# A change to a kernel

A Trainium2 kernel in raw Bass. Each change is traced through the code before it is run; then its result is given, and at the end why.

## The inputs

From the reference program:

~~~python
D_MODEL = 1024
BATCH = 1
SEQ = 256
DEPTH = 2
N_HEADS = 16
QK_NOPE_DIM = 64
QK_ROPE_DIM = 32
QK_DIM = QK_NOPE_DIM + QK_ROPE_DIM
V_HEAD_DIM = 64
Q_LORA_RANK = 384
KV_LORA_RANK = 256
ROPE_THETA = 10000.0
Q_BLOCK = 128
HYENA_WIDTH = 1024
HYENA_ORDER = 2
SHORT_CONV_WIDTH = 3
FILTER_EMB_DIM = 33
FILTER_HIDDEN = 64
DECAY_TARGET = 1e-2
FAST_DECAY_PCT = 0.3
SLOW_DECAY_PCT = 1.5
N_EXPERTS = 16
EC_CAPACITY_FACTOR = 2
EXPERT_FF = 1408
N_BRANCHES = 2
RMS_EPS = 1e-6
COL_Q = 0
COL_KV = COL_Q + Q_LORA_RANK
COL_KROPE = COL_KV + KV_LORA_RANK
COL_HYENA = COL_KROPE + QK_ROPE_DIM
COL_GATE = COL_HYENA + (HYENA_ORDER + 1) * HYENA_WIDTH
IN_COLS = COL_GATE + N_BRANCHES * D_MODEL
kernel_name = "hybrid_mla_hyena_ec_moe_encoder"
~~~

The reference program's inputs, by name, type and shape:

~~~text
x: float32 [1, 256, 1024]
norm1_w: float32 [2, 1024]
w_in: float32 [2, 1024, 5792]
q_a_norm_w: float32 [2, 384]
w_q_b: float32 [2, 384, 1536]
kv_a_norm_w: float32 [2, 256]
w_kv_b: float32 [2, 256, 2048]
q_norm_w: float32 [2, 96]
k_norm_w: float32 [2, 96]
short_conv_w: float32 [2, 3, 3072]
short_conv_b: float32 [2, 3072]
filt_w1: float32 [2, 33, 64]
filt_b1: float32 [2, 64]
filt_freq1: float32 [2, 64]
filt_w2: float32 [2, 64, 64]
filt_b2: float32 [2, 64]
filt_freq2: float32 [2, 64]
filt_w3: float32 [2, 64, 2048]
filt_skip: float32 [2, 2, 1024]
w_attn_branch: float32 [2, 1024, 1024]
w_hyena_branch: float32 [2, 1024, 1024]
w_out: float32 [2, 1024, 1024]
norm2_w: float32 [2, 1024]
router_w: float32 [2, 1024, 16]
expert_w_gate: float32 [2, 16, 1024, 1408]
expert_w_up: float32 [2, 16, 1024, 1408]
expert_w_down: float32 [2, 16, 1408, 1024]
~~~

## The kernel

This version passes the check below. Parts that the changes do not touch are left out, as marked.

~~~python
from contextlib import ExitStack
import concourse.bass as bass
from concourse import mybir
F32 = mybir.dt.float32
ALU = mybir.AluOpType
ACT = mybir.ActivationFunctionType
AX = mybir.AxisListType
ds = bass.ds
P = 128
D, S, DEPTH = 1024, 256, 2
SB, DB = S // P, D // P
NH, NOPE, ROPE, VD = 16, 64, 32, 64
QK = NOPE + ROPE
HALF = ROPE // 2
QR, KVR = 384, 256
LAT = QR + ROPE + KVR
QB, KVB = QR // P, KVR // P
E, FF = 16, 1408
CAP = 2 * S // E
GROUP = P // CAP
NG = E // GROUP
CT = P // CAP
FB = 3
FT = FB * P
NF_TILES = FF // P
TILES = [[FB * j + b for j in range(CT) if FB * j + b < NF_TILES] for b in range(FB)]
QW = [min(FT, FF - FT * j) for j in range(CT)]
ROWS_LAST = CAP * len(TILES[FB - 1])
NF = 384
HW = 512
EPS = 1e-6
FREE = 1
X_FREE = 3
UNIT = DB * 512
NU, RING, RING_UNITS = 17, 5, 14
SLOT_AT = (0, 4096, 9984, 14080, 18176)
SLOT = DB * FF
M1AT = 8192
M2AT = M1AT + DB * LAT
IA = 6
UP_TAIL = IA - (DB - IA)
A_COLS = IA * FF
GBU = 2 * SLOT - A_COLS
SPARE = NF_TILES * D + A_COLS - 12 * 1024 - DB * S - 3072 + 1280
def unit_slot(n):
    return (n + 4) % RING
def uT_block(b):
    return b // 4 % 3 * DB + b // 12 * 4 + b % 4
UNITS_IN_SLOT = [sum(unit_slot(n) == s for n in range(RING_UNITS)) for s in range(RING)]
C_ID = 0
C_COS = P
C_SIN = C_COS + SB * HALF
C_IOTA = C_SIN + SB * HALF
C_ONES = C_IOTA + P
C_EPS = C_ONES + 1
C_SUM = C_EPS + 1
C_F = C_SUM + E
C_IF = C_F + NF
C_FEAT = C_IF + 4 * P
C_N = C_FEAT + S
NK = NF // 4
KSC = QR + KVR
TWO_PI = 6.283185307179586
TWO_PI_PARTS = (6.28125, 0.0019350051879882812, 3.0199159795074593e-07)
ROUND = 12582912.0
PI_BELOW = 3.1415925
V_N1, V_QA, V_KVA = 0, DB, DB + QB
V_CW = V_KVA + KVB
V_CB = V_CW + 3 * 24
V_SKIP = V_CB + 24
V_FB1 = V_SKIP + 16
V_N = V_FB1 + 4
W_N2, W_RT = 0, DB
EP = 32
W_N = DB + DB * EP
def build(nc, x, vecs, fvecs, qkw_in, consts_in, decay_in, w_lat, w_q_b, units_in,
          filt12, filt3, w_ga, w_gbu, w_down, out):
    with ExitStack() as ctx:
        def sb(name, cols):
            return ctx.enter_context(nc.sbuf_tensor(name, [P, cols], F32))
        def sem(name):
            return ctx.enter_context(nc.semaphore(name))
        ring = sb("ring", 2 * SLOT)
        region = sb("region", 12 * 1024 + SPARE + DB * S + 3072)
        R = region[:, 0:12 * 1024]
        aT_t = region[:, 12 * 1024 + SPARE:12 * 1024 + SPARE + DB * S]
        W = region[:, 12 * 1024 + SPARE + DB * S:12 * 1024 + SPARE + DB * S + 3072]
        xt = sb("x", SB * D)
        xnT_t = sb("xnT", DB * S)
        uT_t = sb("uT", 24 * S)
# ... lines 91 to 95 left out
        ps_t = ctx.enter_context(nc.psum_tensor("ps", [P, 8, 512], F32))
        def bank(b, n=512, off=0, rows=P, row0=0):
            return ps_t[row0:row0 + rows, b, off:off + n]
# ... lines 99 to 102 left out
        uT = uT_t[:, :].rearrange("p (c s) -> p c s", s=S)
        aT = aT_t[:, :].rearrange("p (i s) -> p i s", s=S)
# ... lines 105 to 116 left out
        spec = R[:, 0:8192].rearrange("p (n b c) -> p n b c", n=2, b=4)
        z_t = R[:, 8192:10240].rearrange("p (h b c) -> p h b c", h=2, b=SB)
        ab = R[0:NK, 10240:12288].rearrange("p (k c) -> p k c", k=4)
# ... lines 120 to 126 left out
        terms = W[0:NK, 0:2048].rearrange("p (k c) -> p k c", k=4)
        yf = region[0:NK, 12 * 1024:12 * 1024 + 2048].rearrange("p (k c) -> p k c", k=4)
# ... lines 129 to 169 left out
        pos_flat = uT_t[:, 5440:5440 + SB * E]
        sg = [ring[:, M1AT + i * 512:M1AT + (i + 1) * 512] for i in range(3)]
        sg += [region[:, 12 * 1024 + 2048 + i * 512:12 * 1024 + 2560 + i * 512] for i in range(3)]
        sg += [W[:, 2048 + i * 512:2560 + i * 512] for i in range(2)]
        m1 = ring[:, M1AT:M2AT].rearrange("p (i c) -> p i c", i=DB)
        m2 = ring[:, M2AT:M2AT + QB * NH * QK].rearrange("p (i c) -> p i c", i=QB)
        def unit(n):
            if n >= RING_UNITS:
                return R[:, (n - RING_UNITS) * UNIT:(n - RING_UNITS + 1) * UNIT]
            a = SLOT_AT[unit_slot(n)]
            return ring[:, a:a + UNIT]
        def unit8(n):
            return unit(n).rearrange("p (i c) -> p i c", i=DB)
        wkv = unit(0).rearrange("p (i c) -> p i c", i=KVB)
        wg_a = (ring[:, GBU:2 * SLOT], region[:, NF_TILES * D:NF_TILES * D + A_COLS])
        wg_b = ring[:, 0:SLOT - A_COLS]
        wg = [[a[:, i * FF:(i + 1) * FF] for i in range(IA)] + [wg_b[:, i * FF:(i + 1) * FF] for i in range(DB - IA)]
              for a in wg_a]
        wgbu = ring[:, 0:GBU]
        wu = [ring[:, SLOT - A_COLS + i * FF:SLOT - A_COLS + (i + 1) * FF] for i in range(DB)]
        wd = R[:, 0:NF_TILES * D].rearrange("p (r d) -> p r d", r=NF_TILES)
        names = """one_dve consts_in dft_in vec_in fvec_in qkw_in filt_in decay_in wqb_in wgbu_in wu_tail_in out_done
        norm1_rms r_dve r2_dve xT_psum xw_dve xw_act r_psum xnT_dve lat_psum lat_rms lat_ready latT_psum latT_dve latT_act
        filt_psum arg_dve sin_act q_psum q_act kv_psum kv_dve ksq_act qkss_dve qkrms_act qw_pool kw_pool rqk_dve qkr_pool qkw_scaled qk_ready
        proj_psum conv_act conv_dve
        qkT_psum qkT_act score_psum max_dve exp_act p_dve pT_psum pT_dve pv_psum oT_act
        f3_psum h_dve habs_act habs_pool dft_psum hsum_psum hodd_act spec_dve
        zT_psum z_act zf_psum odd_act b_dve b_pool prod_dve yf_dve y_psum post_dve
        gate_psum branch_psum sig_act merged_dve
        wout_psum xmid_dve norm2_rms xn2_act xn2T_psum xn2T_dve xn2T_act lgT_psum lgT_dve lg_psum lmax_dve lexp_act
        aff_dve affT_psum pos_dve pos_psum
        pick_dve xs_psum xs_dve gsel_dve gselT_psum gselT_act gate_a gate_done up_done sil_act hid_dve hT_psum hT_dve
        o_psum o_act o_dve y2_psum x_dve""".split()
        s = {n: sem(n) for n in names}
        x_in = [sem(f"x_in{t}") for t in range(SB)]
        wlat_in = [sem(f"wlat_in{k}") for k in range(2)]
        wd_in = [sem(f"wd_in{b}") for b in range(3)]
        wga_in = [sem(f"wga_in{i}") for i in range(2)]
        unit_in = [sem(f"unit_in{i}") for i in range(RING)]
        late_in = [sem(f"late_in{i}") for i in range(NU - RING_UNITS)]
        block = ctx.enter_context(nc.Block())
        @block.sync
        def _(sp):
            for L in range(DEPTH):
                def unit_is_used(n):
                    if n == 0:
                        sp.wait_ge(s["kv_psum"], (L + 1) * 8)
                    elif n < 7:
                        sp.wait_ge(s["proj_psum"], L * 24 + 4 * n)
                    elif n < 11:
                        sp.wait_ge(s["gate_psum"], L * 8 + (4 if n < 9 else 8))
                    elif n < 15:
                        sp.wait_ge(s["branch_psum"], L * 8 + (4 if n < 13 else 8))
                    else:
                        sp.wait_ge(s["wout_psum"], L * 4 + 2 * (n - 14))
                if L == 0:
                    for t in range(SB):
                        sp.dma_start(x3[:, t], x[0, t * P:(t + 1) * P]).then_inc(x_in[t], 16)
                else:
                    sp.wait_ge(s["post_dve"], L * 4 + FREE)
                    sp.dma_start(vec[:, :], vecs[L]).then_inc(s["vec_in"], 16)
                sp.wait_ge(s["up_done"], L * E + FREE)
                for k in range(2):
                    cols = slice(DB * LAT // 2 * k, DB * LAT // 2 * (k + 1))
# ... lines 234 to 238 left out
                if L == 0:
                    sp.dma_start(cst[:, C_F:C_N], consts_in[:, C_F:C_N]).then_inc(s["dft_in"], 16)
                sp.wait_ge(s["xs_dve"], L * NG + FREE)
                sp.dma_start(fvec[:, :], fvecs[L]).then_inc(s["fvec_in"], 16)
                def load_gate_a(e):
                    sp.dma_start(wg_a[e % 2], w_ga[L * E + e]).then_inc(wga_in[e % 2], 16)
                def load_gate_b_up(e):
                    sp.dma_start(wgbu, w_gbu[L * E + e]).then_inc(s["wgbu_in"], 16)
                def load_gate_b_up_first(k):
                    cols = (slice(0, SLOT_AT[2]), slice(SLOT_AT[2], GBU))[k]
                    sp.dma_start(wgbu[:, cols], w_gbu[L * E, :, cols]).then_inc(s["wgbu_in"], 16)
                def load_gate_b_up_last(e):
                    for cols, arrived in ((slice(0, A_COLS), "wgbu_in"), (slice(A_COLS, 2 * SLOT - A_COLS), "wu_tail_in")):
                        sp.dma_start(wgbu[:, cols], w_gbu[L * E + e, :, cols]).then_inc(s[arrived], 16)
                def load_down(e):
                    sp.dma_start(R[:, 0:NF_TILES * D], w_down[L * E + e]).then_inc(wd_in[0], 16)
                def load_down_block(e, b, arrived):
                    cols = slice(CT * D * b, CT * D * b + len(TILES[b]) * D)
                    sp.dma_start(R[:, cols], w_down[L * E + e, :, cols]).then_inc(arrived, 16)
                for n in range(2, RING_UNITS):
                    if n == 3:
                        sp.wait_ge(s["q_psum"], (L + 1) * 6)
                    if n >= RING:
                        unit_is_used(n - RING)
                    sp.dma_start(unit(n), units_in[L, n]).then_inc(unit_in[unit_slot(n)], 16)
                for k, (reader, count) in enumerate((("prod_dve", 2), ("prod_dve", 4), ("yf_dve", 4))):
                    sp.wait_ge(s[reader], L * 4 + count)
                    sp.dma_start(unit(RING_UNITS + k), units_in[L, RING_UNITS + k]).then_inc(late_in[k], 16)
                unit_is_used(9)
                unit_is_used(10)
                load_gate_a(0)
                unit_is_used(11)
                unit_is_used(12)
                sp.wait_ge(s["merged_dve"], L * 8 + 3)
                load_gate_b_up_first(0)
                unit_is_used(13)
                load_gate_b_up_first(1)
                for b in range(FB):
# ... lines 277 to 281 left out
                for e in range(1, E):
                    if e < E - 1:
                        sp.wait_ge(s["gate_a"], L * E + e)
                        load_gate_a(e + 1)
                    sp.wait_ge(s["up_done"], L * E + e + FREE)
                    (load_gate_b_up if e < E - 1 else load_gate_b_up_last)(e)
                    sp.wait_ge(s["o_psum"], L * E + e + FREE)
                    if e < E - 1:
                        load_down(e)
                    else:
                        for b in range(FB):
                            load_down_block(e, b, wd_in[b])
# ... lines 294 to 297 left out
        def _(pool):
            for L in range(DEPTH):
                pool.wait_ge(s["qkw_scaled"], L + 1)
                for b in range(SB):
                    pool.wait_ge(s["q_act"], L * 6 + 3 * (b + 1))
                    nc.gpsimd.tensor_tensor(
                        q4[:, b], q4[:, b], qkw[:, 0:QK].unsqueeze(1).to_broadcast([P, NH, QK]),
                        ALU.mult).then_inc(s["qw_pool"], 1)
                for b in range(SB):
                    pool.wait_ge(s["ksq_act"], L * 2 + b + 1)
                    nc.gpsimd.tensor_tensor(
                        k4[:, b, :, 0:NOPE], k4[:, b, :, 0:NOPE],
                        qkw[:, QK:QK + NOPE].unsqueeze(1).to_broadcast([P, NH, NOPE]),
                        ALU.mult).then_inc(s["kw_pool"], 1)
                pool.drain()
                pool.wait_ge(s["rqk_dve"], L + 1)
                nc.gpsimd.tensor_tensor(
                    q4[:, 1], q4[:, 1], rqk[:, NH:2 * NH].unsqueeze(2).to_broadcast([P, NH, QK]),
                    ALU.mult).then_inc(s["qkr_pool"], 1)
                nc.gpsimd.tensor_tensor(
                    k4[:, 1, :, 0:NOPE], k4[:, 1, :, 0:NOPE],
                    rqk[:, 3 * NH:4 * NH].unsqueeze(2).to_broadcast([P, NH, NOPE]),
                    ALU.mult).then_inc(s["qkr_pool"], 1)
                for it in range(4):
                    pool.wait_ge(s["habs_act"], L * 4 + it + 1)
                    nc.gpsimd.tensor_tensor(habs[:, 0:HW], habs[:, 0:HW], habs[:, HW:2 * HW],
                                            ALU.add).then_inc(s["habs_pool"], 1)
                for it in range(4):
                    n, c = it // 2, it % 2
                    hb = [spec[0:NK, n, 2 + f, c * HW:(c + 1) * HW] for f in range(2)]
                    for f in range(2):
                        pool.wait_ge(s["b_dve"], L * 8 + 2 * it + f + 1)
                        nc.gpsimd.tensor_tensor(terms[:, 2 + f], ab[:, 2 + f], hb[f], ALU.mult)
                        m = nc.gpsimd.tensor_tensor(ab[:, 2 + f], ab[:, 2 + f], hb[1 - f], ALU.mult)
                    m.then_inc(s["b_pool"], 1)
        @block.tensor
        def _(pe):
            mm = nc.tensor.matmul
            tp = nc.tensor.transpose
            def unit_arrived(L, n):
                if n >= RING_UNITS:
                    pe.wait_ge(late_in[n - RING_UNITS], 16 * (L + 1))
                else:
                    pe.wait_ge(unit_in[unit_slot(n)], 16 * (L * UNITS_IN_SLOT[unit_slot(n)] + n // RING + 1))
            for n in ("gate_done", "up_done", "o_psum"):
                pe.sem_inc(s[n], FREE)
            for L in range(DEPTH):
                pe.wait_ge(s["consts_in"], 16)
                for k in range(4):
                    t, c = k // 2, k % 2
                    if L == 0:
                        pe.wait_ge(x_in[t], 16)
                    else:
                        pe.wait_ge(s["x_dve"], L * E * 4 + X_FREE - 3 + k)
                    for i in range(4 * c, 4 * c + 4):
# ... lines 353 to 355 left out
                def xw_arrived(i):
                    if i == 4:
                        pe.wait_ge(s["xw_dve"], L + 1)
                    else:
                        pe.wait_ge(s["xw_act"], 3 * L + (1, 2, None, 3)[i // 2])
                for t in range(SB):
# ... lines 362 to 379 left out
                def next_block():
                    b = next(blocks)
                    n, j = 1 + b // 4, b % 4
                    if j == 0:
                        unit_arrived(L, n)
                    if b >= 2:
                        pe.wait_ge(s["conv_dve"], L * 24 + b - 1)
                    half_block(b, 0)
                    def rest():
                        half_block(b, 1).then_inc(s["proj_psum"], 1)
                    return rest
                def half_block(b, k):
                    n, j = 1 + b // 4, b % 4
                    for i in range(4 * k, 4 * k + 4):
                        m = mm(bank(b % 2, S), unit8(n)[:, i, j * P:(j + 1) * P], xnT[:, i],
                               start=i == 0, stop=i == DB - 1)
                    return m
# ... lines 397 to 412 left out
                for g in range(6):
# ... lines 414 to 420 left out
                    if g == 1:
                        pe.wait_ge(s["consts_in"], 16)
                        pe.wait_ge(s["sin_act"], 2 * L + 1)
                        mm(bank(7, S), w12[:, 64:64 + P], h1T, start=True, stop=True).then_inc(s["filt_psum"], 1)
                unit_arrived(L, 0)
                for g in range(8):
# ... lines 427 to 436 left out
                gates = iter([(i, g) for i in range(DB) for g in range(2)])
                def next_gates():
                    i, g = next(gates)
                    if i % 4 == 0:
                        n = 7 + 2 * (i // 4) + g
                        unit_arrived(L, n)
                    if i >= 2 and g == 0:
                        pe.wait_ge(s["sig_act"], L * 8 + i)
                    gate_product(i, g, bank(7 if i else 2, S, g * S))
                def gate_product(i, g, dst):
                    for k in range(DB):
                        m = mm(dst, unit8(7 + 2 * (i // 4) + g)[:, k, i % 4 * P:(i % 4 + 1) * P], xnT[:, k],
                               start=k == 0, stop=k == DB - 1)
                    if g == 1:
                        m.then_inc(s["gate_psum"], 1)
# ... lines 452 to 496 left out
                pe.wait_ge(s["oT_act"], (L + 1) * (NH // 2))
                def filter_time(it):
                    n, c = it // 2, it % 2
                    if it == 0:
                        pe.wait_ge(s["sin_act"], 2 * L + 2)
                    else:
                        pe.wait_ge(s["h_dve"], L * 4 + it)
                    for t in range(SB):
                        k = slice(64 * t, 64 * (t + 1))
                        m = mm(bank(t), h2T[k], w3[k, n * D + c * HW:n * D + (c + 1) * HW], start=True, stop=True)
                    m.then_inc(s["f3_psum"], 1)
                def basis(par, f):
                    a = C_F + (2 * par + f) * NK
                    return cst[:, a:a + NK]
                def filter_spectrum(it):
                    pe.wait_ge(s["h_dve"], L * 4 + it + 1)
                    for f in range(2):
                        if it >= 1:
                            pe.wait_ge(s["spec_dve"], L * 12 + 3 * (it - 1) + f + 1)
                        for par in range(2):
                            m = mm(bank(3 + 2 * f + par, rows=NK), basis(par, f), hflt[:, it % 2, par], start=True, stop=True)
                        m.then_inc(s["dft_psum"], 1)
                def filter_sum(it):
                    pe.wait_ge(s["habs_pool"], L * 4 + it + 1)
                    if it == 0:
                        pe.wait_ge(s["sig_act"], L * 8 + 1)
                    else:
                        pe.wait_ge(s["spec_dve"], L * 12 + 3 * it)
                    for j in range(4):
                        m = mm(bank(2, 1, j), habs[:, j * P:(j + 1) * P], ones, start=True, stop=True)
                    m.then_inc(s["hsum_psum"], 1)
                def z_transposed(it):
                    n, c = it // 2, it % 2
                    if it == 0:
                        pe.wait_ge(s["h_dve"], (L + 1) * 4)
                    if it >= 1:
                        pe.wait_ge(s["z_act"], L * 4 + it)
                    if it >= 2:
                        pe.wait_ge(s["b_dve"], L * 8 + 2 * it)
                        pe.wait_ge(s["post_dve"], L * 4 + it - 1 + FREE)
                    for par in range(2):
                        for j in range(4):
                            m = tp(bank(par, P, j * P), uT[:, 4 * c + j, par::2], ident)
                    m.then_inc(s["zT_psum"], 1)
                def to_spectrum(it):
                    n, c = it // 2, it % 2
                    pe.wait_ge(s["z_act"], L * 4 + max(it + 1, 2))
                    if it == 0:
                        pe.wait_ge(s["spec_dve"], (L + 1) * 12)
                    else:
                        pe.wait_ge(s["b_dve"], L * 8 + 2 * it)
                    for f in range(2):
                        for par in range(2):
                            m = mm(bank(2 * f + par, rows=NK), basis(par, f), z_t[:, c, par], start=True, stop=True)
                        m.then_inc(s["zf_psum"], 1)
                def from_spectrum(it):
                    pe.wait_ge(s["yf_dve"], L * 4 + it + 1)
                    if it >= 1:
                        pe.wait_ge(s["post_dve"], L * 4 + it - 1 + FREE + 1)
                    for j in range(4):
                        for par in range(2):
                            for f in range(2):
                                a = C_IF + (2 * par + f) * P
                                m = mm(bank(5 + j // 2, P, (j % 2) * S + par * P), yf[:, 2 * par + f, j * P:(j + 1) * P],
                                       cst[0:NK, a:a + P], start=f == 0, stop=f == 1)
                        if j % 2:
                            m.then_inc(s["y_psum"], 1)
                def more_gates(count):
                    for _ in range(count):
                        next_gates()
                filter_time(0)
                for it in range(4):
                    if it < 3:
                        filter_time(it + 1)
                    filter_spectrum(it)
                    if it < 3:
                        more_gates(1)
                    else:
                        z_transposed(0)
                    filter_sum(it)
                z_transposed(1)
                more_gates(1)
                to_spectrum(0)
                more_gates(2)
                to_spectrum(1)
                from_spectrum(0)
                more_gates(3)
                z_transposed(2)
                from_spectrum(1)
                to_spectrum(2)
                more_gates(1)
                z_transposed(3)
                to_spectrum(3)
                more_gates(1)
                from_spectrum(2)
                more_gates(3)
                from_spectrum(3)
                for i in range(DB):
                    c, j = i // 4, i % 4
                    for g in range(2):
                        n = 11 + 2 * c + g
                        if j == 0:
                            unit_arrived(L, n)
                        if g == 0 and i >= 2:
                            pe.wait_ge(s["merged_dve"], L * 8 + i - 1)
                        if g == 1 and i == 0:
                            pe.wait_ge(s["post_dve"], (L + 1) * 4 + FREE)
                        for k in range(DB):
                            m = mm(bank(2 * (i % 2) + 1, S, g * S), unit8(n)[:, k, j * P:(j + 1) * P],
                                   (uT if g else aT)[:, k], start=k == 0, stop=k == DB - 1)
                    m.then_inc(s["branch_psum"], 1)
                def x_transposed(c):
                    for t in range(SB):
                        pe.wait_ge(s["xmid_dve"], L * 4 + 2 * c + t + 1)
                        for b in (2 * c, 2 * c + 1):
                            for i in (2 * b, 2 * b + 1):
                                m = tp(bank(b, P, i % 2 * S + t * P), x3[:, t, i * P:(i + 1) * P], ident)
                            if t == 1:
                                m.then_inc(s["xn2T_psum"], 1)
                pe.wait_ge(s["merged_dve"], L * 8 + 7)
                for c in range(2):
                    n = 15 + c
                    unit_arrived(L, n)
                    for t in range(SB):
                        if c and t:
                            x_transposed(0)
                        for k in range(DB):
                            if c == 0 and t == 0 and k == DB - 1:
                                pe.wait_ge(s["merged_dve"], (L + 1) * 8)
                            m = mm(bank(4 + 2 * c + t), mT[:, k, t * P:(t + 1) * P], unit8(n)[:, k],
                                   start=k == 0, stop=k == DB - 1)
                        m.then_inc(s["wout_psum"], 1)
# ... lines 629 to 651 left out
                def group(g, last):
                    pe.wait_ge(s["pick_dve"], L * NG + g + 1)
                    pe.wait_ge(s["xn2_act"], L + 1)
                    pe.wait_ge(s["o_act"], L * E + g * GROUP + FREE)
                    pe.wait_ge(s["o_dve"], L * E + g * GROUP + FREE)
                    for i in range(DB):
                        for t in range(SB):
                            m = mm(bank(i // 4, P, (i % 4) * P), xn2[:, t, i * P:(i + 1) * P], pick[:, t],
                                   start=t == 0, stop=t == SB - 1)
                        if i % 4 == 3:
                            m.then_inc(s["xs_psum"], 1)
                    pe.wait_ge(s["xs_dve"], L * NG + g + 1 + FREE)
                    for q in range(GROUP):
                        e = g * GROUP + q
                        n = L * E + e
                        def product(b, w, i):
                            for j in range(CT):
                                m = mm(bank(b, QW[j], rows=CAP, row0=CAP * j), xs[:, i, q * CAP:(q + 1) * CAP],
                                       w[i][:, j * FT:j * FT + QW[j]], start=i == 0, stop=i == DB - 1)
                            return m
                        pe.wait_ge(wga_in[q % 2], 8 * L * E + 32 * g + 16 * (q // 2) + 16)
                        pe.wait_ge(s["sil_act"], n + FREE)
                        for i in range(IA):
                            m = product(2, wg[q % 2], i)
# ... lines 676 to 679 left out
                        m.then_inc(s["gate_done"], 1)
                        pe.wait_ge(s["hid_dve"], n + FREE)
                        for i in range(DB):
                            if last and q == GROUP - 1 and i == UP_TAIL:
# ... lines 684 to 689 left out
                        m.then_inc(s["gselT_psum"], 1)
                        pe.wait_ge(s["hid_dve"], n + 1 + FREE)
                        for b in range(FB):
                            r = CAP * len(TILES[b])
                            m = tp(bank(5, r, b * P), hid_e[0:r, b * P:(b + 1) * P], ident[0:r, 0:r])
                        m.then_inc(s["hT_psum"], 1)
                        pe.wait_ge(s["hT_dve"], n + 1)
                        pe.wait_ge(s["o_act"], n + FREE)
                        pe.wait_ge(s["o_dve"], n + FREE)
                        for b in range(FB):
                            if b == 0:
# ... lines 701 to 711 left out
                        for k in range(4):
                            t, c = k // 2, k % 2
                            if k == 0:
                                pe.wait_ge(s["o_act"], n + 1 + FREE)
                            if k == 1:
                                pe.wait_ge(s["o_dve"], n + 1 + FREE)
                            pe.wait_ge(s["x_dve"], n * 4 + max(k - 1, 0) + X_FREE)
                            mm(bank(6 + k % 2), gselT[:, t * P:(t + 1) * P], o_sb[:, c * 512:(c + 1) * 512],
# ... lines 720 to 724 left out
        def _(act):
            af = nc.scalar.activation
            def conv(L, b):
                ch = uT_block(b)
                act.wait_ge(s["proj_psum"], L * 24 + b + 1)
                af(uT[:, ch], bank(b % 2, S), ACT.Identity, bias=vec[:, V_CB + ch:V_CB + ch + 1],
                   scale=vec[:, V_CW + 24 + ch:V_CW + 25 + ch]).then_inc(s["conv_act"], 1)
            def load_sqrt_table():
                af(small[:, 339:340], small[:, 338:339], ACT.Sqrt)
# ... lines 734 to 739 left out
            for L in range(DEPTH):
                load_sqrt_table()
                def squares_of_x(t):
                    if L == 0:
                        act.wait_ge(x_in[t], 16)
                    else:
                        act.wait_ge(s["x_dve"], L * E * 4 + X_FREE - 2 + 2 * t)
                    af(W[:, t * D:(t + 1) * D], x3[:, t], ACT.Square, accum_out=n1[:, t:t + 1])
# ... lines 748 to 798 left out
                for h in range(NH + 1):
# ... lines 800 to 809 left out
                    if h >= 1 and h % 2 == 0:
                        g = h - 1
                        act.wait_ge(s["pv_psum"], L * (NH // 2) + g // 2 + 1)
                        af(aT[:, g // 2], bank(7, S), ACT.Copy).then_inc(s["oT_act"], 1)
                def sigmoids(i, dst, b):
                    act.wait_ge(s["gate_psum"], L * 8 + i + 1)
                    af(dst, bank(b), ACT.Sigmoid).then_inc(s["sig_act"], 1)
                sigmoids(0, sg[0], 2)
                def abs_h(it):
                    act.wait_ge(s["h_dve"], L * 4 + it + 1)
                    if it >= 1:
                        act.wait_ge(s["hsum_psum"], L * 4 + it)
                    af(habs, W[:, 1024 * (it % 2):1024 * (it % 2 + 1)], ACT.Abs).then_inc(s["habs_act"], 1)
                def z_out(it):
                    act.wait_ge(s["zT_psum"], L * 4 + it + 1)
                    for par in range(2):
                        m = af(z_t[:, it % 2, par], bank(par), ACT.Copy)
                    m.then_inc(s["z_act"], 1)
                def odd_filter(it):
                    n, c = it // 2, it % 2
                    for f in range(2):
                        act.wait_ge(s["dft_psum"], L * 8 + 2 * it + f + 1)
                        af(spec[0:NK, n, 2 + f, c * HW:(c + 1) * HW], bank(4 + 2 * f, rows=NK),
                           ACT.Copy).then_inc(s["hodd_act"], 1)
                def odd_z(it):
                    if it >= 1:
                        act.wait_ge(s["prod_dve"], L * 4 + it)
                    for f in range(2):
                        act.wait_ge(s["zf_psum"], L * 8 + 2 * it + f + 1)
                        af(ab[:, 2 + f], bank(2 * f + 1, rows=NK), ACT.Copy).then_inc(s["odd_act"], 1)
                abs_h(0)
                odd_filter(0)
                abs_h(1)
                odd_filter(1)
                sigmoids(1, sg[1], 7)
                abs_h(2)
                odd_filter(2)
                abs_h(3)
                odd_filter(3)
                z_out(0)
                z_out(1)
                sigmoids(2, sg[2], 7)
                odd_z(0)
                sigmoids(3, sg[3], 7)
                odd_z(1)
                sigmoids(4, sg[4], 7)
                z_out(2)
                odd_z(2)
                sigmoids(5, sg[5], 7)
                z_out(3)
                odd_z(3)
                for i in range(6, DB):
                    sigmoids(i, sg[i], 7)
                def squares(c):
                    act.wait_ge(s["xmid_dve"], L * 4 + 2 * c + 2)
                    for t in range(SB):
                        af(W[:, t * HW:(t + 1) * HW], x3[:, t, c * HW:(c + 1) * HW], ACT.Square,
                           accum_out=(n2, n2b)[c][:, t:t + 1])
                    act.drain()
                def scaled_copies(b):
                    act.wait_ge(s["xn2T_psum"], L * 4 + b + 1)
                    for i in (2 * b, 2 * b + 1):
                        m = af(aT[:, i], bank(b, S, (i % 2) * S), ACT.Copy, scale=fvec[:, W_N2 + i:W_N2 + i + 1])
                    m.then_inc(s["xn2T_act"], 1)
                load_sqrt_table()
# ... lines 875 to 891 left out
                with act.Fori(0, E) as e:
                    n = L * E + e
                    act.wait_ge(s["gate_done"], n + 1 + FREE)
                    act.wait_ge(s["hid_dve"], n + FREE)
                    af(sil[:, 0:2 * P], bank(2, 2 * P), ACT.Silu)
                    af(sil[0:ROWS_LAST, 2 * P:FT], bank(2, P, 2 * P, rows=ROWS_LAST),
                       ACT.Silu).then_inc(s["sil_act"], 1)
                    act.wait_ge(s["gselT_psum"], n + 1)
                    af(gselT, bank(4, S), ACT.Copy).then_inc(s["gselT_act"], 1)
                    act.wait_ge(s["o_psum"], n + 1 + FREE)
                    af(o_sb[:, 0:512], bank(0), ACT.Copy).then_inc(s["o_act"], 1)
        @block.vector
        def _(dve):
            tt, ts, stt = nc.vector.tensor_tensor, nc.vector.tensor_scalar, nc.vector.scalar_tensor_tensor
            recip, copy, reduce = nc.vector.reciprocal, nc.vector.tensor_copy, nc.vector.tensor_reduce
            def conv(L, b):
                ch = uT_block(b)
                dve.wait_ge(s["conv_act"], L * 24 + b + 1)
                pb = b % 2
                stt(uT[:, ch, 1:S], bank(pb, S - 1), vec[:, V_CW + ch:V_CW + ch + 1], uT[:, ch, 1:S],
                    ALU.mult, ALU.add)
                dve.drain()
                stt(uT[:, ch, 0:S - 1], bank(pb, S - 1, 1), vec[:, V_CW + 48 + ch:V_CW + 49 + ch],
                    uT[:, ch, 0:S - 1], ALU.mult, ALU.add).then_inc(s["conv_dve"], 1)
            def sine_argument(L, k):
                dve.wait_ge(s["filt_psum"], 2 * L + k + 1)
# ... lines 918 to 931 left out
            def rope(T, A, B, cos, sin, swap=None):
                tt(A, T, cos, ALU.mult)
                tt(B[:, :, 0], T[:, :, 1], sin, ALU.mult)
                tt(B[:, :, 1], T[:, :, 0], sin, ALU.mult)
                dve.drain()
                tt(T[:, :, 0], A[:, :, 0], B[:, :, 0], ALU.subtract)
                tt(T[:, :, 1], A[:, :, 1], B[:, :, 1], ALU.add)
# ... lines 939 to 942 left out
            for L in range(DEPTH):
# ... lines 944 to 993 left out
                for g in range(8):
# ... lines 995 to 1002 left out
                    if 1 <= g < 5:
                        dve.wait_ge(s["q_act"], L * 6 + (3 if g < 3 else 6))
                        r = 8 * (g - 1)
                        reduce(ssqk[:, r:r + 8], qsq_rows[:, r:r + 8], AX.X, ALU.add)
# ... lines 1007 to 1062 left out
                def decayed(it):
                    if it == 0:
                        dve.wait_ge(s["decay_in"], 16 * (L + 1))
                    if it >= 2:
                        dve.wait_ge(s["dft_psum"], L * 8 + 2 * (it - 1))
                        dve.wait_ge(s["habs_act"], L * 4 + it - 1)
                    dve.wait_ge(s["f3_psum"], L * 4 + it + 1)
                    c = it % 2
                    for t in range(SB):
                        m = tt(hflt[:, it % 2, t], bank(t), decay[:, t, c * HW:(c + 1) * HW], ALU.mult)
                    m.then_inc(s["h_dve"], 1)
                decayed(0)
                for it in range(4):
                    n, c = it // 2, it % 2
                    cs = slice(c * HW, (c + 1) * HW)
                    if it < 3:
                        decayed(it + 1)
                    for f in range(2):
                        dve.wait_ge(s["hodd_act"], L * 8 + 2 * it + f + 1)
                        even, odd = bank(3 + 2 * f, rows=NK), spec[0:NK, n, 2 + f, cs]
                        tt(spec[0:NK, n, f, cs], even, odd, ALU.add)
                        tt(odd, even, odd, ALU.subtract).then_inc(s["spec_dve"], 1)
                    dve.wait_ge(s["hsum_psum"], L * 4 + it + 1)
                    k = n * DB + 4 * c
                    copy(hsum[:, k:k + 4], bank(2, 4)).then_inc(s["spec_dve"], 1)
                    dve.drain()
                    recip(hinv[:, k:k + 4], hsum[:, k:k + 4])
                    tt(hskip[:, k:k + 4], hsum[:, k:k + 4], vec[:, V_SKIP + k:V_SKIP + k + 4], ALU.mult)
                    dve.drain()
                def products(it):
                    n, c = it // 2, it % 2
                    ha = [spec[0:NK, n, f, c * HW:(c + 1) * HW] for f in range(2)]
                    dve.drain()
                    for f in range(2):
                        dve.wait_ge(s["odd_act"], L * 8 + 2 * it + f + 1)
                        even, odd = bank(2 * f, rows=NK), ab[:, 2 + f]
                        tt(ab[:, f], even, odd, ALU.add)
                        tt(odd, even, odd, ALU.subtract).then_inc(s["b_dve"], 1)
                    dve.drain()
                    for f in range(2):
                        tt(terms[:, f], ab[:, f], ha[f], ALU.mult)
                        tt(ab[:, f], ab[:, f], ha[1 - f], ALU.mult)
                    dve.drain()
                    tt(terms[:, 0], terms[:, 0], terms[:, 1], ALU.subtract)
                    tt(ab[:, 0], ab[:, 0], ab[:, 1], ALU.add)
                    dve.wait_ge(s["b_pool"], L * 4 + it + 1)
                    tt(terms[:, 2], terms[:, 2], terms[:, 3], ALU.subtract)
                    dve.drain()
                    tt(terms[:, 1], ab[:, 2], ab[:, 3], ALU.add).then_inc(s["prod_dve"], 1)
                def spectrum(it):
                    dve.drain()
                    if it >= 1:
                        dve.wait_ge(s["y_psum"], L * 8 + 2 * it)
                    for par, op in enumerate((ALU.add, ALU.subtract)):
                        tt(yf[:, 2 * par], terms[:, 0], terms[:, 2], op)
                        m = tt(yf[:, 2 * par + 1], ab[:, 0], terms[:, 1], op)
                    m.then_inc(s["yf_dve"], 1)
                def gate_z(it):
                    n, c = it // 2, it % 2
                    for jj in range(2):
                        dve.wait_ge(s["y_psum"], L * 8 + 2 * it + jj + 1)
                        b0 = 4 * c + 2 * jj
                        for r in range(2):
                            k = n * DB + b0 + r
                            in_time = uT[:, b0 + r].rearrange("p (m two) -> p m two", two=2)
                            stt(in_time, in_time, hskip[:, k:k + 1],
                                bank(5 + jj, S, r * S).rearrange("p (two m) -> p m two", two=2), ALU.mult, ALU.add)
                        dve.drain()
                        for r in range(2):
                            k = n * DB + b0 + r
                            m = stt(uT[:, b0 + r], uT[:, b0 + r], hinv[:, k:k + 1], uT[:, 8 * (n + 1) + b0 + r],
                                    ALU.mult, ALU.mult)
                    m.then_inc(s["post_dve"], 1)
                products(0)
                spectrum(0)
                products(1)
                gate_z(0)
                spectrum(1)
                gate_z(1)
                products(2)
                spectrum(2)
                products(3)
                gate_z(2)
                spectrum(3)
                gate_z(3)
                for i in range(DB):
                    dve.wait_ge(s["sig_act"], L * 8 + i + 1)
                    dve.wait_ge(s["branch_psum"], L * 8 + i + 1)
                    gm = gm_t[:, i % 2]
                    tt(gm, sg[i], bank(2 * (i % 2) + 1), ALU.mult)
                    dve.drain()
                    tt(mT[:, i], gm[:, 0:S], gm[:, S:2 * S], ALU.add).then_inc(s["merged_dve"], 1)
                for k in range(4):
                    c, t = k // 2, k % 2
                    dve.wait_ge(s["wout_psum"], L * 4 + k + 1)
                    xc = x3[:, t, c * 512:(c + 1) * 512]
                    tt(xc, xc, bank(4 + k), ALU.add).then_inc(s["xmid_dve"], 1)
                dve.wait_ge(s["fvec_in"], 16 * (L + 1))
                for b in (0, 2):
                    dve.wait_ge(s["xn2T_psum"], L * 4 + b + 1)
                    for i in (2 * b, 2 * b + 1):
                        m = ts(aT[:, i], bank(b, S, (i % 2) * S), fvec[:, W_N2 + i:W_N2 + i + 1], None, ALU.mult)
                    m.then_inc(s["xn2T_dve"], 1)
                dve.wait_ge(s["norm2_rms"], L + 1)
# ... lines 1167 to 1196 left out
                with dve.Fori(0, NG) as g:
# ... lines 1198 to 1209 left out
                    for q in range(GROUP):
# ... lines 1211 to 1215 left out
                        m.then_inc(s["gsel_dve"], 1)
                        dve.wait_ge(s["sil_act"], n + 1 + FREE)
                        dve.wait_ge(s["up_done"], n + 1 + FREE)
                        tt(hid_e[:, 0:2 * P], sil[:, 0:2 * P], bank(3, 2 * P), ALU.mult)
                        tt(hid_e[0:ROWS_LAST, 2 * P:FT], sil[0:ROWS_LAST, 2 * P:FT],
                           bank(3, P, 2 * P, rows=ROWS_LAST), ALU.mult).then_inc(s["hid_dve"], 1)
                        dve.wait_ge(s["hT_psum"], n + 1)
                        copy(hT[:, 0:2 * P + ROWS_LAST], bank(5, 2 * P + ROWS_LAST)).then_inc(s["hT_dve"], 1)
                        dve.wait_ge(s["o_psum"], n + 1 + FREE)
                        copy(o_sb[:, 512:1024], bank(1)).then_inc(s["o_dve"], 1)
                        for k in range(4):
                            t, c = k // 2, k % 2
                            dve.wait_ge(s["y2_psum"], n * 4 + k + 1)
                            xc = x3[:, t, c * 512:(c + 1) * 512]
                            tt(xc, xc, bank(6 + k % 2), ALU.add).then_inc(s["x_dve"], 1)
def constants():
    import numpy as np
# ... lines 1233 to 1240 left out
    for par in range(2):
# ... lines 1242 to 1266 left out
def kernel(**inputs):
# ... lines 1268 to 1271 left out
    def cols(v):
        return v.reshape(DEPTH, -1, P).transpose(0, 2, 1)
    def k_major(w):
        return w.reshape(DEPTH, -1, P, w.shape[-1]).transpose(0, 2, 1, 3)
    def k_major_experts(w, tiles):
        w = w.reshape(DEPTH * E, -1, P, w.shape[-1])[:, tiles]
        return w.transpose(0, 2, 1, 3).reshape(DEPTH * E, P, -1)
# ... lines 1279 to 1293 left out
    def half(w, c0):
        return w[..., c0:c0 + HW].reshape(DEPTH, P, UNIT)
# ... lines 1296 to 1317 left out
    for name, v in feed.items():
        v = np.ascontiguousarray(v)
        arrays[name + "_dram"] = v
        args.append(nc.dram_tensor(name + "_dram", v.shape, mybir.dt.from_np(v.dtype), kind="ExternalInput").ap())
    args.append(nc.dram_tensor("out_dram", (1, S, D), F32, kind="ExternalOutput").ap())
# ... lines 1323 to 1326 left out
~~~

## The check

Each version is built for the chip and then run in the instruction-level simulator with its race detector on. The run must end, and the outputs must be finite and agree with the reference within bounds. A version can fail by a data race, a semaphore race, a deadlock, NaN or inf, wrong values, a read of memory that it has not written, or a refusal by the build. The simulator fills memory that was never written with NaN and refuses most reads of bytes that still belong to an earlier tile. The race detector takes semaphore waits and drains, with what follows from them, as order. Queue order serves between TensorE's matmuls and transposes, except in the row-tile case below; on another engine it does not order a compute instruction's write after an earlier compute instruction's read, whatever the distance. It also counts as data races, when nothing orders them, two engines on one PSUM bank and 32-partition quadrant, reads included; two matmuls from different row tiles of one tiling mode into one bank and quadrant; and two Pool instructions in which different Q7 cores both read or both write the same 16 partitions, the cores being counted from each operand's start partition. A wait on an engine's compute instruction covers its earlier compute instructions. Most reads of SBUF or PSUM bytes last written under another tensor's name are refused, padding included.

## Change 1, to the kernel above

~~~diff
--- before.py
+++ after.py
@@ -194,7 +194,7 @@
         proj_psum conv_act conv_dve
         qkT_psum qkT_act score_psum max_dve exp_act p_dve pT_psum pT_dve pv_psum oT_act
         f3_psum h_dve habs_act habs_pool dft_psum hsum_psum hodd_act spec_dve
-        zT_psum z_act zf_psum odd_act b_dve b_pool prod_dve yf_dve y_psum post_dve
+        zT_psum z_act zf_psum odd_act b_dve prod_dve yf_dve y_psum post_dve
         gate_psum branch_psum sig_act merged_dve
         wout_psum xmid_dve norm2_rms xn2_act xn2T_psum xn2T_dve xn2T_act lgT_psum lgT_dve lg_psum lmax_dve lexp_act
         aff_dve affT_psum pos_dve pos_psum
@@ -261,7 +261,7 @@
                     if n >= RING:
                         unit_is_used(n - RING)
                     sp.dma_start(unit(n), units_in[L, n]).then_inc(unit_in[unit_slot(n)], 16)
-                for k, (reader, count) in enumerate((("prod_dve", 2), ("prod_dve", 4), ("yf_dve", 4))):
+                for k, (reader, count) in enumerate((("prod_dve", 2), ("prod_dve", 4), ("prod_dve", 4))):
                     sp.wait_ge(s[reader], L * 4 + count)
                     sp.dma_start(unit(RING_UNITS + k), units_in[L, RING_UNITS + k]).then_inc(late_in[k], 16)
                 unit_is_used(9)
@@ -322,14 +322,6 @@
                     pool.wait_ge(s["habs_act"], L * 4 + it + 1)
                     nc.gpsimd.tensor_tensor(habs[:, 0:HW], habs[:, 0:HW], habs[:, HW:2 * HW],
                                             ALU.add).then_inc(s["habs_pool"], 1)
-                for it in range(4):
-                    n, c = it // 2, it % 2
-                    hb = [spec[0:NK, n, 2 + f, c * HW:(c + 1) * HW] for f in range(2)]
-                    for f in range(2):
-                        pool.wait_ge(s["b_dve"], L * 8 + 2 * it + f + 1)
-                        nc.gpsimd.tensor_tensor(terms[:, 2 + f], ab[:, 2 + f], hb[f], ALU.mult)
-                        m = nc.gpsimd.tensor_tensor(ab[:, 2 + f], ab[:, 2 + f], hb[1 - f], ALU.mult)
-                    m.then_inc(s["b_pool"], 1)
         @block.tensor
         def _(pe):
             mm = nc.tensor.matmul
@@ -561,50 +553,67 @@
                                        cst[0:NK, a:a + P], start=f == 0, stop=f == 1)
                         if j % 2:
                             m.then_inc(s["y_psum"], 1)
-                def more_gates(count):
-                    for _ in range(count):
-                        next_gates()
+                def branch(i, g):
+                    c, j = i // 4, i % 4
+                    n = 11 + 2 * c + g
+                    if j == 0:
+                        unit_arrived(L, n)
+                    if i < 2 and g == 0:
+                        pe.wait_ge(s["b_dve"], (L + 1) * 8)
+                    elif i < 2:
+                        pe.wait_ge(s["post_dve"], (L + 1) * 4 + FREE)
+                    elif g == 0:
+                        pe.wait_ge(s["merged_dve"], L * 8 + i - 1)
+                    for k in range(DB):
+                        m = mm(bank(2 * (i % 2) + 1, S, g * S), unit8(n)[:, k, j * P:(j + 1) * P],
+                               (uT if g else aT)[:, k], start=k == 0, stop=k == DB - 1)
+                    if g == 1:
+                        m.then_inc(s["branch_psum"], 1)
                 filter_time(0)
-                for it in range(4):
-                    if it < 3:
-                        filter_time(it + 1)
-                    filter_spectrum(it)
-                    if it < 3:
-                        more_gates(1)
-                    else:
-                        z_transposed(0)
-                    filter_sum(it)
+                next_gates()
+                filter_time(1)
+                filter_spectrum(0)
+                filter_sum(0)
+                filter_time(2)
+                filter_spectrum(1)
+                filter_sum(1)
+                filter_time(3)
+                filter_spectrum(2)
+                filter_sum(2)
+                z_transposed(0)
+                filter_spectrum(3)
                 z_transposed(1)
-                more_gates(1)
+                filter_sum(3)
+                next_gates()
                 to_spectrum(0)
-                more_gates(2)
+                next_gates()
+                next_gates()
                 to_spectrum(1)
+                next_gates()
                 from_spectrum(0)
-                more_gates(3)
+                next_gates()
                 z_transposed(2)
+                next_gates()
+                to_spectrum(2)
+                next_gates()
                 from_spectrum(1)
-                to_spectrum(2)
-                more_gates(1)
+                next_gates()
                 z_transposed(3)
+                next_gates()
                 to_spectrum(3)
-                more_gates(1)
+                next_gates()
                 from_spectrum(2)
-                more_gates(3)
+                next_gates()
+                branch(0, 0)
+                next_gates()
+                next_gates()
                 from_spectrum(3)
-                for i in range(DB):
-                    c, j = i // 4, i % 4
-                    for g in range(2):
-                        n = 11 + 2 * c + g
-                        if j == 0:
-                            unit_arrived(L, n)
-                        if g == 0 and i >= 2:
-                            pe.wait_ge(s["merged_dve"], L * 8 + i - 1)
-                        if g == 1 and i == 0:
-                            pe.wait_ge(s["post_dve"], (L + 1) * 4 + FREE)
-                        for k in range(DB):
-                            m = mm(bank(2 * (i % 2) + 1, S, g * S), unit8(n)[:, k, j * P:(j + 1) * P],
-                                   (uT if g else aT)[:, k], start=k == 0, stop=k == DB - 1)
-                    m.then_inc(s["branch_psum"], 1)
+                branch(1, 0)
+                branch(0, 1)
+                branch(1, 1)
+                for i in range(2, DB):
+                    branch(i, 0)
+                    branch(i, 1)
                 def x_transposed(c):
                     for t in range(SB):
                         pe.wait_ge(s["xmid_dve"], L * 4 + 2 * c + t + 1)
@@ -841,22 +850,22 @@
                 odd_filter(0)
                 abs_h(1)
                 odd_filter(1)
-                sigmoids(1, sg[1], 7)
                 abs_h(2)
                 odd_filter(2)
                 abs_h(3)
+                z_out(0)
                 odd_filter(3)
-                z_out(0)
                 z_out(1)
+                sigmoids(1, sg[1], 7)
+                odd_z(0)
                 sigmoids(2, sg[2], 7)
-                odd_z(0)
+                odd_z(1)
                 sigmoids(3, sg[3], 7)
-                odd_z(1)
-                sigmoids(4, sg[4], 7)
                 z_out(2)
                 odd_z(2)
+                sigmoids(4, sg[4], 7)
+                z_out(3)
                 sigmoids(5, sg[5], 7)
-                z_out(3)
                 odd_z(3)
                 for i in range(6, DB):
                     sigmoids(i, sg[i], 7)
@@ -1089,33 +1098,33 @@
                     recip(hinv[:, k:k + 4], hsum[:, k:k + 4])
                     tt(hskip[:, k:k + 4], hsum[:, k:k + 4], vec[:, V_SKIP + k:V_SKIP + k + 4], ALU.mult)
                     dve.drain()
-                def products(it):
-                    n, c = it // 2, it % 2
-                    ha = [spec[0:NK, n, f, c * HW:(c + 1) * HW] for f in range(2)]
+                def sums(it):
                     dve.drain()
                     for f in range(2):
                         dve.wait_ge(s["odd_act"], L * 8 + 2 * it + f + 1)
                         even, odd = bank(2 * f, rows=NK), ab[:, 2 + f]
                         tt(ab[:, f], even, odd, ALU.add)
                         tt(odd, even, odd, ALU.subtract).then_inc(s["b_dve"], 1)
+                def products(it):
+                    n, c = it // 2, it % 2
+                    filt = spec[0:NK, n, :, c * HW:(c + 1) * HW]
+                    by_part = [t.rearrange("p (k f) c -> p f k c", f=2) for t in (filt, ab, terms)]
+                    filt_f, ab_f, terms_f = [[t[:, f] for f in range(2)] for t in by_part]
+                    dve.drain()
+                    tt(terms[:, :], ab[:, :], filt, ALU.mult)
                     dve.drain()
                     for f in range(2):
-                        tt(terms[:, f], ab[:, f], ha[f], ALU.mult)
-                        tt(ab[:, f], ab[:, f], ha[1 - f], ALU.mult)
+                        tt(ab_f[f], ab_f[f], filt_f[1 - f], ALU.mult)
                     dve.drain()
-                    tt(terms[:, 0], terms[:, 0], terms[:, 1], ALU.subtract)
-                    tt(ab[:, 0], ab[:, 0], ab[:, 1], ALU.add)
-                    dve.wait_ge(s["b_pool"], L * 4 + it + 1)
-                    tt(terms[:, 2], terms[:, 2], terms[:, 3], ALU.subtract)
+                    tt(terms_f[0], terms_f[0], terms_f[1], ALU.subtract)
                     dve.drain()
-                    tt(terms[:, 1], ab[:, 2], ab[:, 3], ALU.add).then_inc(s["prod_dve"], 1)
+                    tt(terms_f[1], ab_f[0], ab_f[1], ALU.add).then_inc(s["prod_dve"], 1)
                 def spectrum(it):
                     dve.drain()
                     if it >= 1:
                         dve.wait_ge(s["y_psum"], L * 8 + 2 * it)
                     for par, op in enumerate((ALU.add, ALU.subtract)):
-                        tt(yf[:, 2 * par], terms[:, 0], terms[:, 2], op)
-                        m = tt(yf[:, 2 * par + 1], ab[:, 0], terms[:, 1], op)
+                        m = tt(yf[:, 2 * par:2 * par + 2], terms[:, 0:2], terms[:, 2:4], op)
                     m.then_inc(s["yf_dve"], 1)
                 def gate_z(it):
                     n, c = it // 2, it % 2
@@ -1133,14 +1142,18 @@
                             m = stt(uT[:, b0 + r], uT[:, b0 + r], hinv[:, k:k + 1], uT[:, 8 * (n + 1) + b0 + r],
                                     ALU.mult, ALU.mult)
                     m.then_inc(s["post_dve"], 1)
+                sums(0)
                 products(0)
                 spectrum(0)
+                sums(1)
+                gate_z(0)
                 products(1)
-                gate_z(0)
                 spectrum(1)
+                sums(2)
                 gate_z(1)
                 products(2)
                 spectrum(2)
+                sums(3)
                 products(3)
                 gate_z(2)
                 spectrum(3)
~~~

### Trace

1. Hunks in order.
 - Names: `b_pool` removed.
 - SP: the third late load (unit 16, `R[8192:12288]`) now waits `prod_dve` 4 instead of `yf_dve` 4.
 - Pool: the four-trip product loop on `terms`, `ab`, `spec` is removed.
 - PE: `more_gates` is removed, `branch(i, g)` added, and the calls unrolled in a new order (banks 0-7; `gate_psum`, `branch_psum`, `b_dve`, `post_dve`).
 - ACT: `z_out(0)` comes before `odd_filter(3)`; sigmoids 1-5 come later.
 - DVE: `products` is split into `sums` and `products`, with wide operands; `spectrum` reads `terms` alone; the call order changes.

2. Removed semaphore. The increment in the Pool loop and `dve.wait_ge(s["b_pool"], ...)` both go. No other printed line names `b_pool`. Pool now ends after `habs_pool`, and nothing printed waits for more.

3. Gate count. `gates` yields 16 pairs. The old calls were 3+1+2+3+1+1+3 = 14, so (0,0) and (0,1) were issued in omitted lines. The new calls are 1+1+2+1+1+1+1+1+1+1+1+2 = 14. The iterator ends exactly at (7,1), with `gate_psum` at 8.

4. Is bank 7 free for (1,0), now issued before `filter_time(1)`'s `h_dve` wait? Its last ACT reader is `af(aT[:, g // 2], bank(7, S), ACT.Copy)`, and PE has passed `pe.wait_ge(s["oT_act"], (L + 1) * (NH // 2))`. The sine use precedes `sin_act` 2L+2. Unit 7 already served (0,0). No reader remains.

5. Filter phase at L=0. PE order: time 0, (1,0), time 1, spectrum 0, sum 0, time 2, spectrum 1, sum 1, time 3, spectrum 2, sum 2, zT 0, spectrum 3, zT 1, sum 3.
 zT 0 needs `h_dve` 4. DVE's `decayed(3)` needs `dft_psum` 4, `habs_act` 2 and `f3_psum` 4, all issued earlier. It is also the last reader of banks 0 and 1.
 ACT's `abs_h(3)` needs `hsum_psum` 3, from sum 2. `z_out(0)` needs `zT_psum` 1, and zT 1 needs `z_act` 1. `odd_filter(3)` needs `dft_psum` 8, whose matmuls wait `spec_dve` 7 and 8. DVE reaches those with `odd_filter(2)`. Sum 3 waits `habs_pool` 4 and `spec_dve` 9. No cycle forms.

6. Does an earlier `z_out(1)` hit a buffer still live? It writes `R[9216:10240]` and may now precede `filter_sum(3)`, which reads `habs`. The definitions of `habs`, `decay` and `w3` are in lines left out. `decay` is dead after `h_dve` 4, and `w3` after `f3_psum` 4, which `decayed(3)` waited for; zT 0 waits `h_dve` 4. As for `habs`, `z_out(0)` could already overlap sum 3 before the change, so only the second half of `z_t` is newly exposed. The printed lines do not place `habs`; this stays a small residue.

7. Spectrum phase, PE against ACT and DVE.
 - Gate (1,1) makes `gate_psum` 2. `to_spectrum(0)` needs `z_act` 2 and `spec_dve` 12, so banks 0-3 are read out.
 - (2,0) waits `sig_act` 2, from `sigmoids(1)` after `z_out(1)`. (2,1) follows.
 - `to_spectrum(1)` waits `b_dve` 2: `sums(0)` after `odd_z(0)`.
 - (3,0) waits `sig_act` 3, given by `sigmoids(2)` on `gate_psum` 3.
 - `from_spectrum(0)` waits `yf_dve` 1. Then (3,1).
 - zT 2 waits `b_dve` 4 (`sums(1)`, needing `odd_z(1)` on `prod_dve` 1 and `zf_psum` 4) and `post_dve` 2, which is `gate_z(0)` with the FREE offset.
 The middle trip is satisfiable.

8. Later trips.
 - (4,0) needs `sig_act` 4: `sigmoids(3)` follows `odd_z(1)`.
 - `to_spectrum(2)` needs `z_act` 3 and `b_dve` 4: ACT has read banks 0, 1 and 3, DVE banks 0 and 2.
 - `from_spectrum(1)` needs `yf_dve` 2 and `post_dve` 2. (5,0) needs `sig_act` 5, after `odd_z(2)`.
 - zT 3 needs `b_dve` 6 (`sums(2)`) and `post_dve` 3 (`gate_z(1)`, `y_psum` 4). `to_spectrum(3)` needs `z_act` 4, and (6,0) `sig_act` 6; ACT runs `z_out(3)`, then `sigmoids(5)` on `gate_psum` 6.
 - `from_spectrum(2)` needs `yf_dve` 3. (6,1) gives `gate_psum` 7. `branch(0, 0)` needs `b_dve` 8: `odd_z(3)` wants `prod_dve` 3 and `zf_psum` 8, both already in motion.
 - (7,0) needs `sig_act` 7. `from_spectrum(3)` needs `yf_dve` 4 and `post_dve` 4: `products(3)`, `gate_z(2)`, `spectrum(3)` ask at most `y_psum` 6, from `from_spectrum(2)`.
 Every wait has an earlier producer.

9. Does `branch(0, 0)` collide on bank 1? That bank last held `to_spectrum(3)`, f=0, par=1, read by ACT in `odd_z(3)`. DVE raises `b_dve` to 8 only after `odd_act` 8, so the wait carries ACT's reads of banks 1 and 3 and DVE's of 0 and 2. `branch(1, 0)` in bank 3 is covered likewise. `aT` was complete at the `oT_act` wait.
 `branch(0, 1)` starts a second group in bank 1's other columns once the first group has finished. In the Trainium skill's PSUM page, a first matmul clears written bits and not data, so the first half survives.

10. Branch order: (0,0), (1,0), (0,1), (1,1), then i from 2. `branch_psum` rises on g=1 only, after both halves of that i. i=2, g=0 waits `merged_dve` 1 before reusing bank 1; i=7 waits 6. Units are 11, 12 for i<4 and 13, 14 after. Unit 11 needs unit 6 used; unit 12 needs `gate_psum` 4, reached at (3,1). SP frees 11 and 12 at `branch_psum` 4, after `branch(3, 1)`.

11. Arithmetic. `filt`, `ab` and `terms` are each [96, 4, 512], and the split gives index 2k+f. The first product is `terms[2k+f] = ab[2k+f]*filt[2k+f]`; then `ab[2k+f] *= filt[2k+1-f]`. These are the old DVE pair (k=0) and Pool pair (k=1).
 Next `terms[0]-=terms[1]` and `terms[2]-=terms[3]`; then `terms[1]=ab[0]+ab[1]` and `terms[3]=ab[2]+ab[3]`. In `spectrum`, `yf[2par]` is terms 0 op terms 2, and `yf[2par+1]` is terms 1 op terms 3. The old code had the first sum in `ab[:, 0]` and the second in `terms[:, 1]`. The values agree.

12. Operands: fp32 SBUF starting at partition 0, dim 0 stepping one row, two free dims (strides 1024 for `spec`, 512 for `ab` and `terms`, doubled in the split views). Shapes match at (4,512) and (2,512); only `b` is split, so `rearrange` needs no contiguity.

13. DVE hazards. `products` drains before reading `ab`, before overwriting it, before the subtraction and before overwriting `terms_f[1]`. `spectrum` and `sums` both drain first. `products(1)` writes `terms` after a drain that finishes `spectrum(0)`'s reads. `terms` overlies the filter buffer in W; `products(0)` follows `odd_act` 2, hence all PE filter matmuls and ACT's `abs_h(3)`. `yf` is rewritten only after `y_psum` 2*it.

14. Can ACT's `odd_z(it)` overwrite `ab[:, 2 + f]` too soon? It waits `prod_dve` it, carried by the last `ab` reader of the previous trip. `spectrum` no longer reads `ab`.

15. Unit 16 covers `z_t` and `ab`. At `prod_dve` 4 the last `ab` read is complete, and `odd_act` 8 implies that `to_spectrum(3)` has read `z_t`. `spectrum(3)` reads W only. Unit 14 over `spec` n=0 waits `prod_dve` 2, after `products(1)`; unit 15 waits 4. The Pool readers that `b_pool` once covered are gone.

16. `gate_z(0)` after `sums(1)` touches `uT` chunks 0-3, last read by zT 0; zT 2 waits for its `post_dve`. The sigmoids that moved write their `sg` later than before.

17. Weighing: no fault appears in the printed lines. The riskiest new access is unit 16's earlier DMA over `ab`, closed by `tt(terms_f[1], ab_f[0], ab_f[1], ALU.add).then_inc(s["prod_dve"], 1)` as the last `ab` read. Early `branch(0, 0)` is closed by `b_dve` 8. What remains is the unseen place of `habs`. The forecast is a pass.

Verdict before the run: it passes the check (chance of passing: 88 in 100).

### Result

The version passed the check. It also gave the right result on a Trainium2 chip.

## Why change 1 passed

A near version failed with a data race:

~~~text
RaceCondition: Single-core race (core 0)
WRITE(region) without proper synchronization with prior op READ(region) which is DVE instruction #245, but this WRITE is only synchronized with DVE instructions through #244.
Prior Instruction I-5945 : DVE TensorTensor out=[dt.float32@region_set+17920:[[20992, 96], [1, 2048]]] in=[dt.float32@region_set+10240:[[20992, 96], [1, 2048]], dt.float32@region_set:[[20992, 96], [1024, 4], [1, 512]]] op=AluOpType.mult 
[cut]
~~~

From that version to this one:

~~~diff
--- before.py
+++ after.py
@@ -1113,4 +1113,5 @@
                     dve.drain()
                     tt(terms[:, :], ab[:, :], filt, ALU.mult)
+                    dve.drain()
                     for f in range(2):
                         tt(ab_f[f], ab_f[f], filt_f[1 - f], ALU.mult)
~~~

It holds because each reuse of `ab` inside the new `products` is fenced by a drain. The place most easily broken is the wide product `tt(terms[:, :], ab[:, :], filt, ALU.mult)`, which reads all four parts of `ab`. The loop after it overwrites them in place with `tt(ab_f[f], ab_f[f], filt_f[1 - f], ALU.mult)`. The `dve.drain()` between the two orders those writes after that read.

The near version lacks only this line. Its message names the prior read, I-5945: output at 17920, which is the start of `terms` (12288 + 3584 + 2048), with inputs at 10240, the start of `ab`, and at 0, the first `spec` block. That is `products(0)`. The write is ordered only through DVE #244, one short of #245. The part of the message printed here does not show the writing instruction; it is likely the first in-place multiply, which follows at once and writes `ab`. The deciding rule is stated with the check: off TensorE, queue order does not order a compute instruction's write after an earlier compute instruction's read.

The earlier load of unit 16 over `ab` and `z_t` holds because the last `ab` read carries `prod_dve`. The early `branch(0, 0)` holds because `b_dve` 8 follows the reads of bank 1. This version also gave the right result on the chip; the near version on a chip is not run.

The trace in hindsight. The forecast was right. Step 13 decided it: its drain "before overwriting it" is exactly the line the near version lacks. Steps 9, 14 and 15 close other new accesses. The gate counts (14 and 14), the offset waits on `post_dve`, and `b_dve` 8 all recount. Steps 3, 4 and 6 rest partly on left-out lines: the first two gate products, the sine reader of bank 7, and the place of `habs`. The pass settles the doubt of step 6 for the checker: `z_out(1)` before `filter_sum(3)` raises no race. Step 17 ranked unit 16's load as riskiest, while the shown race concerned the in-place multiply.

To carry over. When several Vector multiplies are merged into one wide read followed by in-place writes of the same buffer, check for a drain between that read and the first overwrite, because the checker does not take queue order there as order.
